# Four-branch hybrid sequence-mixing block with gated merge and output projection

A Trainium2 kernel in Tile, and a series of changes to it. Each change is traced through the code, then its result is given.

The kernel normalises 512 tokens of width 2048 and keeps the transposed result as float32r high and low halves in `hh` and `hl`; weight pieces split the same way stream through the three-slot tags "wr", "wh" and "wl" in the order of `build_sequence`, except that the last four put their halves in tag "m". Four branches run in turn, a state-space scan, a gated convolution, differential attention and sliding-window attention; each leaves eight `yh`/`yl` pairs, which `gates` multiplies with branch weights and sigmoid gates and adds into `merged`. TensorE accumulates in PSUM tags "acc", "tr", "s0", "s1" and "o", while ScalarE and VectorE evacuate the results and, with GpSimd, combine them in SBUF tags "t", "hd", "yh" and "yl"; tag "tb" holds attention bias loaded by DMA. A last phase multiplies `merged` by `w_out`, adds the residual and normalises. Semaphores are generated from the reads and writes of each tile, and a slot passes to a later tile of its tag once every accessor of the earlier tile is done.

## The inputs

The reference program's inputs, by name, type and shape:

~~~text
x: float32 [1, 512, 2048]
norm_w: float32 [1, 2048]
w_in: float32 [1, 2048, 20496]
diff_lambda: float32 [1, 4, 64]
diff_subln_w: float32 [1, 128]
swa_sinks: float32 [1, 16]
ssd_conv_w: float32 [1, 4, 1536]
ssd_conv_b: float32 [1, 1536]
ssd_dt_bias: float32 [1, 16]
ssd_a_log: float32 [1, 16]
ssd_d: float32 [1, 16]
ssd_norm_w: float32 [1, 1024]
conf_conv_w: float32 [1, 31, 1024]
conf_conv_b: float32 [1, 1024]
conf_ln_w: float32 [1, 1024]
conf_ln_b: float32 [1, 1024]
w_branch: float32 [1, 4, 1024, 2048]
w_out: float32 [1, 2048, 2048]
rel_bias: float32 [32, 24]
final_norm_w: float32 [2048]
~~~

## The kernel

This version passes the check below.

~~~python
import math
from contextlib import ExitStack
import numpy as np
import concourse.bass as bass
import concourse.tile as tile
from concourse import mybir
from concourse._compat import with_exitstack
from concourse.masks import make_identity, make_upper_triangular
F32 = mybir.dt.float32
F32R = mybir.dt.float32r
BF16 = mybir.dt.bfloat16
AF = mybir.ActivationFunctionType
ALU = mybir.AluOpType
AX = mybir.AxisListType
PSUM = bass.MemoryType.PSUM
DRAM = bass.MemoryType.DRAM
P = 128
S = 512
D = 2048
NT = S // P
KT = D // P
BW = 1024
NB = BW // P
EPS = 1e-6
BIG = -1e30
LAM_INIT = 0.8 - 0.6 * math.exp(-0.3 * 0)
AQ, AK, AV, AG = 0, 1024, 2048, 3072
BQ, BK, BV, BG = 4096, 5120, 5376, 5632
CX, CB, CC = 6656, 7680, 7936
CDT, CZ = 8192, 8208
DV, DGT, DG = 9232, 10256, 11280
MG = 12304
GLA = 4
DLAG = 2
PLA = 6
def build_sequence():
    seq = []
    def proj(col):
        for half in range(2):
            seq.append(("p", col, half))
    def gates(br):
        def gate(c):
            proj(MG + br * D + c * P)
        for c in range(GLA):
            gate(c)
        for c in range(KT):
            seq.append(("u", br, c))
            if c + GLA < KT:
                gate(c + GLA)
    for g in range(2):
        proj(CB + g * P)
        proj(CC + g * P)
        for j in range(4):
            proj(CX + (g * 4 + j) * P)
        for j in range(4):
            proj(CZ + (g * 4 + j) * P)
    gates(2)
    for c in range(NB + DLAG):
        if c < NB:
            proj(DV + c * P)
            proj(DGT + c * P)
        if c >= DLAG:
            proj(DG + (c - DLAG) * P)
    gates(3)
    for h in range(8):
        if h % 4 == 0:
            for k2 in range(KT // 2):
                seq.append(("v", AV + h * P, k2 * 2, 2, S))
        proj(AQ + h * P)
        proj(AK + h * P)
        proj(AG + h * P)
    gates(0)
    for j in range(2):
        proj(BK + j * P)
        proj(BV + j * P)
    for j in range(8):
        proj(BQ + j * P)
        proj(BG + j * P)
    gates(1)
    for eb in range(3):
        for k2 in range(KT // 2):
            seq.append(("o", eb * S, k2 * 2, 2, S))
    for eh in range(2):
        for k4 in range(KT // 4):
            seq.append(("o", 3 * S + eh * 256, k4 * 4, 4, 256))
    return seq
@with_exitstack
def hybrid_trunk(ctx, tc, x, norm_w, w_in, diff_lambda, diff_subln_w, swa_sinks, ssd_conv_w,
                 ssd_conv_b, ssd_dt_bias, ssd_a_log, ssd_d, ssd_norm_w, conf_conv_w, conf_conv_b,
                 conf_ln_w, conf_ln_b, w_branch, w_out, rel_bias, final_norm_w, onehot, ext, out,
                 dbg=None):
    nc = tc.nc
    V, A, G, T = nc.vector, nc.scalar, nc.gpsimd, nc.tensor
    const = ctx.enter_context(tc.tile_pool(name="const", bufs=1))
    hp = ctx.enter_context(tc.tile_pool(name="hp", bufs=4))
    mp = ctx.enter_context(tc.tile_pool(name="mp", bufs=4))
    yp = ctx.enter_context(tc.tile_pool(name="yp", bufs=NB))
    wp = ctx.enter_context(tc.tile_pool(name="wp", bufs=3))
    tp = ctx.enter_context(tc.tile_pool(name="tp", bufs=9))
    sp = ctx.enter_context(tc.tile_pool(name="sp", bufs=4))
    ps = ctx.enter_context(tc.tile_pool(name="ps", bufs=1, space=PSUM))
    dram = ctx.enter_context(tc.tile_pool(name="dram", bufs=1, space=DRAM))
    def acc_tile():
        return ps.tile([P, S], F32, tag="acc", bufs=3, name="acc")
    def tr_tile():
        return ps.tile([P, S], F32, tag="tr", bufs=2, name="tr")
    def s_tile(m):
        return ps.tile([P, S], F32, tag=f"s{m}", name=f"s{m}")
    def o_tile():
        return ps.tile([P, S], F32, tag="o", name="o")
    def tmp(n=S):
        return tp.tile([P, 544], F32, tag="t", name="t")[:, :n]
    def keep(tag):
        return yp.tile([P, S], F32, tag=tag, name="keep_" + tag)
    def hold(dt=F32):
        return tp.tile([P, S], dt, tag="hd", bufs=6, name="hd")
    def split(src, hi, lo):
        A.copy(hi, src)
        V.tensor_tensor(lo, src, hi.bitcast(F32), op=ALU.subtract)
    xt = []
    for t in range(NT):
        xx = mp.tile([P, D], F32, tag="m", name="xt")
        nc.sync.dma_start(xx, x[0, t * P:(t + 1) * P, :])
        xt.append(xx)
    nw4 = keep("yh")
    nc.scalar.dma_start(nw4[:4], bass.AP(norm_w.tensor, norm_w.offset, [[S, 4], [1, S]]))
    ident = const.tile([P, P], F32, name="ident")
    make_identity(nc, ident)
    mhalf = const.tile([P, 8], F32, name="mhalf")
    G.memset(mhalf, -0.5)
    tri = const.tile([P, P], F32, name="tri")
    anti = const.tile([P, P], F32, name="anti")
    ones = const.tile([P, P], F32, name="ones")
    rows = tmp(3 * P).rearrange("p (a b) -> p a b", a=3)
    def pow_rstd(dst, src, n, scale):
        u = sp.tile([P, 8], F32, tag="pw", name="pw")
        V.tensor_scalar(u[:, :n], src, scale, EPS, op0=ALU.mult, op1=ALU.add)
        G.tensor_tensor(dst, u[:, :n], mhalf[:, :n], op=ALU.pow)
    nwb = []
    for r in range(4):
        pt = tr_tile() if r % 2 == 0 else s_tile(r // 2)
        T.matmul(pt, lhsT=ident[:4, r:r + 1].to_broadcast([4, P]), rhs=nw4[:4, :], start=True, stop=True)
        w = keep("yh")
        A.copy(w, pt)
        nwb.append(w)
    hhq = [hp.tile([P, 4, S], F32R, tag="hh", name="hh") for _ in range(4)]
    hlq = [hp.tile([P, 4, S], F32R, tag="hl", name="hl") for _ in range(4)]
    hh = [hhq[k // 4][:, k % 4, :] for k in range(KT)]
    hl = [hlq[k // 4][:, k % 4, :] for k in range(KT)]
    ssq = const.tile([P, NT, 2], F32, name="ssq")
    sst = const.tile([P, NT], F32, name="sst")
    rst = const.tile([P, NT], F32, name="rst")
    banks = [acc_tile, acc_tile, acc_tile, lambda: s_tile(0), lambda: s_tile(1), tr_tile, tr_tile, o_tile]
    for t in range(NT):
        for c in range(2):
            junk = tp.tile([P, 1088], BF16, tag="t", name="junk")[:, :2 * S]
            A.activation(junk, xt[t][:, c * 2 * S:(c + 1) * 2 * S], AF.Square, accum_out=ssq[:, t, c:c + 1])
        V.tensor_tensor(sst[:, t:t + 1], ssq[:, t, 0:1], ssq[:, t, 1:2], op=ALU.add)
        pow_rstd(rst[:, t:t + 1], sst[:, t:t + 1], 1, 1.0 / D)
        dg = tmp(P)
        V.tensor_scalar(dg, ident, rst[:, t:t + 1], None, op0=ALU.mult)
        for c in range(4):
            xw = keep("yl")
            (G if c == 3 else V).tensor_tensor(xw, xt[t][:, c * S:(c + 1) * S], nwb[c], op=ALU.mult)
            pt = banks[(t * 4 + c) % 8]()
            for b in range(4):
                T.matmul(pt[:, b * P:(b + 1) * P], lhsT=xw[:, b * P:(b + 1) * P], rhs=dg, start=True, stop=True)
            ptv = pt.rearrange("p (k r) -> p k r", k=4)
            hi = hhq[c][:, :, t * P:(t + 1) * P]
            A.copy(hi, ptv)
            V.tensor_tensor(hlq[c][:, :, t * P:(t + 1) * P], ptv, hi.bitcast(F32), op=ALU.subtract)
    make_upper_triangular(nc, tri, 1.0, True)
    G.memset(anti, 0.0)
    G.affine_select(anti, anti, [[1, P]], ALU.not_equal, 1.0, base=-(P - 1), channel_multiplier=1)
    G.memset(ones, 1.0)
    def bcast_row(ap, n, name, src=None):
        t = const.tile([P, n], F32, name=name)
        G.dma_start(t, bass.AP(ap.tensor, ap.offset, [[0, P], [1, n]]))
        return t
    VR = [("cb", ssd_conv_b, 12), ("fb", conf_conv_b, 8), ("lw", conf_ln_w, 8),
          ("lb", conf_ln_b, 8), ("sn", ssd_norm_w, 8), ("sl", diff_subln_w, 1), ("cw", ssd_conv_w, 48)]
    base, off = 0, {}
    for nm, ap, n in VR:
        G.dma_start(rows[base:base + n, 0, :], bass.AP(ap.tensor, ap.offset, [[P, n], [1, P]]))
        off[nm] = base
        base += n
    NV = base
    for a in range(2):
        G.dma_start(rows[:124, 1 + a, :],
                    bass.AP(conf_conv_w.tensor, conf_conv_w.offset + a * 124 * P, [[P, 124], [1, P]]))
    cols = const.tile([P, NV + 248], F32, name="cols")
    pt = tr_tile()
    T.transpose(pt[:, :NV], rows[:NV, 0, :], ident[:NV, :NV])
    for a in range(2):
        T.transpose(pt[:, (a + 1) * P:(a + 1) * P + 124], rows[:124, 1 + a, :], ident[:124, :124])
    V.tensor_copy(cols[:, :NV], pt[:, :NV])
    for a in range(2):
        V.tensor_copy(cols[:, NV + a * 124:NV + (a + 1) * 124], pt[:, (a + 1) * P:(a + 1) * P + 124])
    def col(nm, i):
        return cols[:, off[nm] + i:off[nm] + i + 1]
    seq = build_sequence()
    w_in_v = w_in[0].rearrange("(k p) n -> p k n", p=P)
    w_br_v = w_branch[0].rearrange("b (k p) n -> b p k n", p=P)
    w_out_v = w_out[0].rearrange("(k p) n -> p k n", p=P)
    pieces = {}
    last_w = []
    state = {"made": 0, "used": 0}
    def make_piece(i):
        key = seq[i]
        late = False
        if key[0] == "p":
            _, a, b = key
            src, sh = w_in_v[:, b * 8:(b + 1) * 8, a:a + P], [P, 8, P]
        elif key[0] == "u":
            _, a, b = key
            src, sh = w_br_v[a, :, :, b * P:(b + 1) * P], [P, 8, P]
        else:
            _, e0, k0, nk, ne = key
            src, sh = (w_in_v if key[0] == "v" else w_out_v)[:, k0:k0 + nk, e0:e0 + ne], [P, nk, ne]
            late = key[0] == "o" and e0 == 3 * S + 256
        raw = wp.tile(sh, F32, tag="wr", name="wr")
        nc.sync.dma_start(raw, src)
        if late:
            if not last_w:
                for _ in range(4):
                    last_w.append(mp.tile([P, 2, 4, 256], F32R, tag="m", name="last_w"))
            hi, lo = last_w[key[2] // 4][:, 0], last_w[key[2] // 4][:, 1]
        else:
            hi = wp.tile(sh, F32R, tag="wh", name="wh")
            lo = wp.tile(sh, F32R, tag="wl", name="wl")
        A.copy(hi, raw)
        V.tensor_tensor(lo, raw, hi.bitcast(F32), op=ALU.subtract)
        pieces[i] = (hi, lo)
    def next_piece(key):
        i = state["used"]
        assert seq[i] == key, (seq[i], key)
        state["used"] += 1
        while state["made"] < min(len(seq), i + PLA + 1):
            make_piece(state["made"])
            state["made"] += 1
        return pieces.pop(i)
    def gemm(acc, keys, xs):
        n = 0
        last = len(keys) * 8 - 1
        for key in keys:
            wh, wl = next_piece(key)
            for k in range(8):
                xh, xl = xs[n]
                T.matmul(acc, lhsT=wh[:, k, :], rhs=xh, start=(n == 0), stop=False)
                T.matmul(acc, lhsT=wh[:, k, :], rhs=xl, start=False, stop=False)
                T.matmul(acc, lhsT=wl[:, k, :], rhs=xh, start=False, stop=(n == last))
                n += 1
    hx = list(zip(hh, hl))
    def proj(c):
        acc = acc_tile()
        gemm(acc, [("p", c, 0), ("p", c, 1)], hx)
        return acc
    def silu_of(acc, dst):
        sg = tmp()
        A.activation(sg, acc, AF.Sigmoid)
        V.tensor_tensor(dst, acc, sg, op=ALU.mult)
    merged = [None] * KT
    def gates(br, ys, first):
        sgs = {}
        def gate(c):
            acc = proj(MG + br * D + c * P)
            sg = hold()
            A.activation(sg, acc, AF.Sigmoid)
            sgs[c] = sg
        for c in range(GLA):
            gate(c)
        for c in range(KT):
            acc = acc_tile()
            gemm(acc, [("u", br, c)], ys)
            if first:
                if c % 4 == 0:
                    merged[c // 4] = mp.tile([P, 4, S], F32, tag="m", name="merged")
                V.tensor_tensor(merged[c // 4][:, c % 4, :], acc, sgs.pop(c), op=ALU.mult)
            else:
                u = tmp()
                V.tensor_tensor(u, acc, sgs.pop(c), op=ALU.mult)
                m = merged[c // 4][:, c % 4, :]
                G.tensor_tensor(m, m, u, op=ALU.add)
            if c + GLA < KT:
                gate(c + GLA)
    def y_pair():
        return (yp.tile([P, S], F32R, tag="yh", name="yh"), yp.tile([P, S], F32R, tag="yl", name="yl"))
    def dump(nm, ys):
        if dbg is not None and nm in dbg:
            for c, (hi, lo) in enumerate(ys):
                t = tmp()
                V.tensor_tensor(t, hi.bitcast(F32), lo.bitcast(F32), op=ALU.add)
                nc.sync.dma_start(dbg[nm][c * P:(c + 1) * P, :], t)
    def row_of_tokens(cols4):
        pt = tr_tile()
        for t in range(NT):
            T.matmul(pt[:, t * P:(t + 1) * P], lhsT=cols4[:, t:t + 1].to_broadcast([P, P]), rhs=ident,
                     start=True, stop=True)
        return pt
    alog = bcast_row(ssd_a_log, 16, "alog")
    dtb = bcast_row(ssd_dt_bias, 16, "dtb")
    drow = bcast_row(ssd_d, 16, "drow")
    neg_a = const.tile([P, 16], F32, name="neg_a")
    dcol = const.tile([P, 8], F32, name="dcol")
    dt = const.tile([P, 4, 16], F32, name="dt")
    acum = const.tile([P, 64], F32, name="acum")
    cdec = const.tile([P, 4, 16], F32, name="cdec")
    sdec = const.tile([P, 4, 16], F32, name="sdec")
    acum_d = dram.tile([64, P], F32, name="acum_d")
    def load_dt():
        raw = tmp(KT * 16).rearrange("p (k c) -> p k c", k=KT)
        G.dma_start(raw, w_in_v[:, :, CDT:CDT + 16])
        w = mp.tile([P, KT, P], F32R, tag="m", name="dtw")
        A.copy(w[:, :, 0:16], raw)
        V.tensor_tensor(w[:, :, 16:32], raw, w[:, :, 0:16].bitcast(F32), op=ALU.subtract)
        A.copy(w[:, :, 32:P].rearrange("p k (c n) -> p k c n", n=16), raw.unsqueeze(2).to_broadcast([P, KT, 6, 16]))
        return w
    def do_dt(w):
        acc = acc_tile()
        for k in range(KT):
            T.matmul(acc, lhsT=w[:, k, :], rhs=hh[k], start=(k == 0), stop=False)
            T.matmul(acc, lhsT=w[:, k, :], rhs=hl[k], start=False, stop=(k == KT - 1))
        draw = tmp()
        V.tensor_copy(draw[:32], acc[:32])
        pt = tr_tile()
        for t in range(NT):
            T.transpose(pt[:, t * 32:(t + 1) * 32], draw[:32, t * P:(t + 1) * P], ident[:32, :32])
        ptv = pt[:, :P].rearrange("p (t c) -> p t c", t=NT)
        lo = tmp(64).rearrange("p (t c) -> p t c", t=NT)
        V.tensor_copy(lo, ptv[:, :, 16:32])
        v = tmp(64).rearrange("p (t c) -> p t c", t=NT)
        V.tensor_tensor(v, ptv[:, :, 0:16], lo, op=ALU.add)
        V.tensor_tensor(v, v, dtb.unsqueeze(1).to_broadcast([P, NT, 16]), op=ALU.add)
        nabs = tmp(64).rearrange("p (t c) -> p t c", t=NT)
        V.tensor_scalar(nabs, v, -1.0, None, op0=ALU.mult)
        V.tensor_tensor(nabs, nabs, v, op=ALU.min)
        u = tmp(64).rearrange("p (t c) -> p t c", t=NT)
        A.activation(u, nabs, AF.Exp)
        den = tmp(64).rearrange("p (t c) -> p t c", t=NT)
        V.tensor_scalar(den, u, 2.0, None, op0=ALU.add)
        V.reciprocal(den, den)
        s1 = u
        V.tensor_tensor(s1, u, den, op=ALU.mult)
        s2 = den
        V.tensor_tensor(s2, s1, s1, op=ALU.mult)
        pl = nabs
        V.tensor_scalar(pl, s2, 2.0 / 17, 2.0 / 15, op0=ALU.mult, op1=ALU.add)
        for n in (13, 11, 9, 7, 5, 3, 1):
            V.tensor_tensor(pl, pl, s2, op=ALU.mult)
            V.tensor_scalar(pl, pl, 2.0 / n, None, op0=ALU.add)
        V.tensor_tensor(pl, pl, s1, op=ALU.mult)
        V.tensor_scalar(v, v, 0.0, None, op0=ALU.max)
        V.tensor_tensor(dt, v, pl, op=ALU.add)
        A.activation(neg_a, alog, AF.Exp)
        V.tensor_scalar(neg_a, neg_a, -1.0, None, op0=ALU.mult)
        da = tmp(64).rearrange("p (t c) -> p t c", t=NT)
        V.tensor_tensor(da, dt, neg_a.unsqueeze(1).to_broadcast([P, NT, 16]), op=ALU.mult)
        daf = da.rearrange("p t c -> p (t c)")
        pt = tr_tile()
        T.matmul(pt[:, 0:64], lhsT=tri, rhs=daf, start=True, stop=True)
        T.matmul(pt[:, 64:128], lhsT=ones, rhs=daf, start=True, stop=True)
        V.tensor_copy(acum, pt[:, 0:64])
        A.activation(cdec.rearrange("p t c -> p (t c)"), pt[:, 64:128], AF.Exp)
        sd = sdec.rearrange("p t c -> p (t c)")
        V.tensor_tensor(sd, pt[:, 64:128], acum, op=ALU.subtract)
        A.activation(sd, sd, AF.Exp)
        pt = tr_tile()
        T.transpose(pt[:64, :P], acum, ident)
        at = tmp(P)
        V.tensor_copy(at[:64], pt[:64, :P])
        G.dma_start(acum_d, at[:64])
        dv = drow.rearrange("p (c h) -> p c h", h=2)
        for hf in range(2):
            V.tensor_copy(dcol[hf * 64:(hf + 1) * 64, :], dv[hf * 64:(hf + 1) * 64, :, hf])
    def conv4(acc, ch, dst):
        pad = tmp(S + 3)
        G.memset(pad[:, 0:3], 0.0)
        A.copy(pad[:, 3:], acc)
        c = tmp()
        V.tensor_scalar(c, pad[:, 0:S], col("cw", ch), col("cb", ch), op0=ALU.mult, op1=ALU.add)
        for j in range(1, 4):
            V.scalar_tensor_tensor(c, pad[:, j:j + S], col("cw", j * 12 + ch), c, op0=ALU.mult, op1=ALU.add)
        sg = tmp()
        A.activation(sg, c, AF.Sigmoid)
        V.tensor_tensor(dst, c, sg, op=ALU.mult)
    ys_c = []
    dtw = load_dt()
    for g in range(2):
        bT, cT = tmp(), tmp()
        conv4(proj(CB + g * P), 8 + g, bT)
        conv4(proj(CC + g * P), 10 + g, cT)
        xT = []
        for j in range(4):
            xj = keep("yh")
            conv4(proj(CX + (g * 4 + j) * P), g * 4 + j, xj)
            xT.append(xj)
        if g == 0:
            do_dt(dtw)
        dtg = dt[:, :, g * 8:(g + 1) * 8]
        xdt = mp.tile([P, NT, S], F32, tag="m", name="xdt")
        xdec = mp.tile([P, NT, S], F32, tag="m", name="xdec")
        for j in range(4):
            pt = tr_tile()
            for t in range(NT):
                T.transpose(pt[:, t * P:(t + 1) * P], xT[j][:, t * P:(t + 1) * P], ident)
            V.tensor_tensor(xdt[:, :, j * P:(j + 1) * P].rearrange("p t (h d) -> p t h d", h=2),
                            pt.rearrange("p (t h d) -> p t h d", t=NT, h=2),
                            dtg[:, :, 2 * j:2 * j + 2].unsqueeze(3).to_broadcast([P, NT, 2, 64]), op=ALU.mult)
        for t in range(NT - 1):
            G.tensor_tensor(xdec[:, t, :].rearrange("p (h d) -> p h d", h=8),
                            xdt[:, t, :].rearrange("p (h d) -> p h d", h=8),
                            sdec[:, t, g * 8:(g + 1) * 8].unsqueeze(2).to_broadcast([P, 8, 64]), op=ALU.mult)
        btok = tmp(3 * P)
        pt = tr_tile()
        for t in range(NT - 1):
            T.transpose(pt[:, t * P:(t + 1) * P], bT[:, t * P:(t + 1) * P], ident)
        A.copy(btok, pt[:, :3 * P])
        prev = [None] * NT
        for t in range(NT - 1):
            st = s_tile(t % 2)
            T.matmul(st, lhsT=btok[:, t * P:(t + 1) * P], rhs=xdec[:, t, :], start=True, stop=True)
            pv = tmp()
            if t == 0:
                V.tensor_copy(pv, st)
            else:
                V.tensor_tensor(pv.rearrange("p (h d) -> p h d", h=8),
                                prev[t].rearrange("p (h d) -> p h d", h=8),
                                cdec[:, t, g * 8:(g + 1) * 8].unsqueeze(2).to_broadcast([P, 8, 64]), op=ALU.mult)
                V.tensor_tensor(pv, pv, st, op=ALU.add)
            prev[t + 1] = pv
        sz = []
        for j in range(4):
            z = keep("yl")
            silu_of(proj(CZ + (g * 4 + j) * P), z)
            sz.append(z)
        for t in range(NT):
            se = mp.tile([P, 2, 8, P], F32, tag="m", name="se")
            row = se[:, 1]
            G.dma_start(row, bass.AP(acum_d.tensor, acum_d.offset + (t * 16 + g * 8) * P,
                                     [[0, P], [P, 8], [1, P]]))
            for h in range(8):
                i = t * 16 + g * 8 + h
                V.tensor_scalar(se[:, 0, h, :], row[:, h, :], acum[:, i:i + 1], 0.0,
                                op0=ALU.subtract, op1=ALU.min)
            A.activation(se[:, 0], se[:, 0], AF.Exp)
            pc = tr_tile()
            T.matmul(pc[:, :P], lhsT=bT[:, t * P:(t + 1) * P], rhs=cT[:, t * P:(t + 1) * P],
                     start=True, stop=True)
            cbm = tmp(P)
            V.tensor_tensor(cbm, pc[:, :P], tri, op=ALU.mult)
            V.tensor_tensor(se[:, 0], se[:, 0], cbm.unsqueeze(1).to_broadcast([P, 8, P]), op=ALU.mult)
            if t > 0:
                A.activation(row, row, AF.Exp)
                G.tensor_tensor(row, row, cT[:, t * P:(t + 1) * P].unsqueeze(1).to_broadcast([P, 8, P]),
                                op=ALU.mult)
            po = o_tile()
            for h in range(8):
                j, hf = h // 2, h % 2
                o = po[hf * 64:(hf + 1) * 64, j * P:(j + 1) * P]
                T.matmul(o, lhsT=xdt[:, t, h * 64:(h + 1) * 64], rhs=se[:, 0, h, :],
                         start=True, stop=(t == 0))
                if t > 0:
                    T.matmul(o, lhsT=prev[t][:, h * 64:(h + 1) * 64], rhs=row[:, h, :],
                             start=False, stop=True)
            for j in range(4):
                xj = xT[j][:, t * P:(t + 1) * P]
                V.scalar_tensor_tensor(xj, xj, dcol[:, g * 4 + j:g * 4 + j + 1], po[:, j * P:(j + 1) * P],
                                       op0=ALU.mult, op1=ALU.add)
        sqs = tmp()
        for j in range(4):
            V.tensor_tensor(xT[j], xT[j], sz[j], op=ALU.mult)
            if j == 0:
                A.activation(sqs, xT[j], AF.Square)
            else:
                sq = tmp()
                A.activation(sq, xT[j], AF.Square)
                G.tensor_tensor(sqs, sqs, sq, op=ALU.add)
        pt = tr_tile()
        for t in range(NT):
            T.matmul(pt[:, t:t + 1], lhsT=sqs[:, t * P:(t + 1) * P], rhs=ones[:, 0:1], start=True, stop=True)
        rs = sp.tile([P, 8], F32, tag="rs", name="rs")
        pow_rstd(rs[:, :4], pt[:, :4], 4, 1.0 / 512)
        rb = row_of_tokens(rs)
        for j in range(4):
            y = tmp()
            V.scalar_tensor_tensor(y, xT[j], col("sn", g * 4 + j), rb, op0=ALU.mult, op1=ALU.mult)
            yh, yl = y_pair()
            split(y, yh, yl)
            ys_c.append((yh, yl))
    dump("c", ys_c)
    gates(2, ys_c, True)
    cv, sgd = [], []
    csum = hold()
    for c in range(NB + DLAG):
        if c < NB:
            vacc = proj(DV + c * P)
            gacc = proj(DGT + c * P)
            pad = tmp(S + 30)
            G.memset(pad[:, 0:30], 0.0)
            sg = tmp()
            A.activation(sg, gacc, AF.Sigmoid)
            V.tensor_tensor(pad[:, 30:], vacc, sg, op=ALU.mult)
            y = keep("yl")
            V.tensor_scalar(y, pad[:, 0:S], cols[:, NV + c:NV + c + 1], col("fb", c), op0=ALU.mult, op1=ALU.add)
            for j in range(1, 31):
                V.scalar_tensor_tensor(y, pad[:, j:j + S], cols[:, NV + j * 8 + c:NV + j * 8 + c + 1], y,
                                       op0=ALU.mult, op1=ALU.add)
            if c == 0:
                G.tensor_copy(csum, y)
            else:
                G.tensor_tensor(csum, csum, y, op=ALU.add)
            cv.append(y)
        if c >= DLAG:
            sg = keep("yh")
            silu_of(proj(DG + (c - DLAG) * P), sg)
            sgd.append(sg)
    pm = s_tile(0)
    T.matmul(pm, lhsT=ones, rhs=csum, start=True, stop=True)
    mean = tmp()
    A.activation(mean, pm, AF.Copy, scale=1.0 / BW)
    for c in range(NB):
        (G if c % 3 == 2 else V).tensor_tensor(cv[c], cv[c], mean, op=ALU.subtract)
        if c == 0:
            A.activation(csum, cv[c], AF.Square)
        else:
            sq = tmp()
            A.activation(sq, cv[c], AF.Square)
            V.tensor_tensor(csum, csum, sq, op=ALU.add)
    pt = tr_tile()
    for t in range(NT):
        T.matmul(pt[:, t:t + 1], lhsT=csum[:, t * P:(t + 1) * P], rhs=ones[:, 0:1], start=True, stop=True)
    rs = sp.tile([P, 8], F32, tag="rs", name="rs")
    pow_rstd(rs[:, :4], pt[:, :4], 4, 1.0 / BW)
    rb = row_of_tokens(rs)
    rbs = hold()
    A.copy(rbs, rb)
    ys_d = []
    for c in range(NB):
        u = tmp()
        V.tensor_tensor(u, cv[c], rbs, op=ALU.mult)
        s2 = tmp()
        A.activation(s2, u, AF.Sigmoid, bias=col("lb", c), scale=col("lw", c))
        A.activation(u, u, AF.Identity, bias=col("lb", c), scale=col("lw", c))
        G.tensor_tensor(s2, s2, sgd[c], op=ALU.mult)
        V.tensor_tensor(u, u, s2, op=ALU.mult)
        yh, yl = y_pair()
        split(u, yh, yl)
        ys_d.append((yh, yl))
    dump("d", ys_d)
    gates(3, ys_d, False)
    rel = const.tile([P, 24], F32, name="rel")
    G.dma_start(rel[:32], rel_bias)
    G.dma_start(rel[32:34], ext)
    vec_d = dram.tile([24, 640], F32, name="vec_d")
    for a in range(2):
        n = 512 if a == 0 else 128
        oh = tmp(n)
        G.dma_start(oh[:34], onehot[:, a * 512:a * 512 + n])
        pt = tr_tile()
        T.matmul(pt[:24, :n], lhsT=rel[:34], rhs=oh[:34], start=True, stop=True)
        vb = tmp(n)
        V.tensor_copy(vb[:24], pt[:24, :n])
        G.dma_start(vec_d[:, a * 512:a * 512 + n], vb[:24])
    def reversed_blocks(ap):
        (ps_, pn), (st, _) = ap.ap
        return bass.AP(ap.tensor, ap.offset + st * (P - 1), [[ps_, pn], [st * P, NT], [-st, P]])
    def halves(m):
        return slice(m * 64, (m + 1) * 64), slice((1 - m) * 64, (2 - m) * 64)
    def queries(acc, at):
        qs = []
        for m in range(2):
            own, other = halves(at[m])
            q = tmp()
            A.activation(q[own].rearrange("p (t r) -> p t r", t=NT), reversed_blocks(acc[halves(m)[0]]),
                         AF.Copy, scale=0.125)
            t = hold(F32R)
            A.copy(t[own], q[own])
            V.tensor_tensor(t[other], q[own], t[own].bitcast(F32), op=ALU.subtract)
            qs.append(t)
        return qs
    def keys(acc, kk, klo):
        k = tmp()
        A.copy(k, acc)
        for m in range(2):
            own, other = halves(m)
            A.copy(kk[m][own], k[own])
            G.tensor_scalar(kk[m][other], k[own], 1.0, None, op0=ALU.mult)
            V.tensor_tensor(klo[own], k[own], kk[m][own].bitcast(F32), op=ALU.subtract)
    def scores(dst, qs, at, i, kk, klo, k0, n):
        own = halves(at)[0]
        T.matmul(dst[:, :n], lhsT=qs[:, i * P:(i + 1) * P], rhs=kk[:, k0:k0 + n], start=True, stop=False)
        T.matmul(dst[:, :n], lhsT=qs[own, i * P:(i + 1) * P], rhs=klo[own, k0:k0 + n], start=False, stop=True)
    def toeplitz(dst, head, start, n):
        G.dma_start(dst, bass.AP(vec_d.tensor, vec_d.offset + head * 640 + start, [[1, P], [1, n]]))
    dl = tmp(256)
    G.dma_start(dl, bass.AP(diff_lambda.tensor, diff_lambda.offset, [[0, P], [1, 256]]))
    dlv = dl.rearrange("p (m a d) -> p m a d", m=2, a=2)
    lp = tmp(128).rearrange("p (m d) -> p m d", m=2)
    V.tensor_tensor(lp, dlv[:, :, 0, :], dlv[:, :, 1, :], op=ALU.mult)
    l2 = const.tile([P, 2], F32, name="l2")
    V.tensor_reduce(l2, lp, axis=AX.X, op=ALU.add)
    A.activation(l2, l2, AF.Exp)
    nlam = const.tile([P, 1], F32, name="nlam")
    V.tensor_tensor(nlam, l2[:, 1:2], l2[:, 0:1], op=ALU.subtract)
    V.tensor_scalar(nlam, nlam, -LAM_INIT, None, op0=ALU.add)
    slw = const.tile([P, 1], F32, name="slw")
    V.tensor_scalar(slw, col("sl", 0), 1.0 - LAM_INIT, None, op0=ALU.mult)
    ys_a = []
    for h in range(8):
        tb = tp.tile([P, S], F32, tag="tb", bufs=2, name="tb")
        toeplitz(tb, h, 0, S)
        if h % 4 == 0:
            accs = [banks[t]() for t in (0, 1, 2, 5)]
            for k2 in range(KT // 2):
                wh, wl = next_piece(("v", AV + h * P, k2 * 2, 2, S))
                for b in range(2):
                    k = k2 * 2 + b
                    for t in range(NT):
                        xh, xl = (hx[k][i][:, t * P:(t + 1) * P] for i in range(2))
                        T.matmul(accs[t], lhsT=xh, rhs=wh[:, b, :], start=(k == 0), stop=False)
                        T.matmul(accs[t], lhsT=xh, rhs=wl[:, b, :], start=False, stop=False)
                        T.matmul(accs[t], lhsT=xl, rhs=wh[:, b, :], start=False, stop=(k == KT - 1))
            vtoks = [keep("yh") for _ in range(4)]
            for t in range(NT):
                for e in range(4):
                    vd, vs = vtoks[e][:, t * P:(t + 1) * P], accs[t][:, e * P:(e + 1) * P]
                    if t % 2 == 0:
                        A.copy(vd, vs)
                    else:
                        V.tensor_copy(vd, vs)
        vtok = vtoks[h % 4]
        qs = queries(proj(AQ + h * P), (0, 1))
        kk, klo = [hold(F32R), hold(F32R)], hold(F32R)
        keys(proj(AK + h * P), kk, klo)
        sg = keep("yl")
        silu_of(proj(AG + h * P), sg)
        po = o_tile()
        ss = sp.tile([P, 8], F32, tag="ss", name="ss")
        for i in range(NT):
            n = (i + 1) * P
            mx = sp.tile([P, 2], F32, tag="mx", name="mx")
            sm = sp.tile([P, 2], F32, tag="sm", name="sm")
            pr = []
            for m in range(2):
                pm = s_tile(m)
                scores(pm, qs[m], m, i, kk[m], klo, 0, max(n, 256))
                p = tmp()
                V.tensor_tensor_reduce(p[:, :n], pm[:, :n], tb[:, (3 - i) * P:(3 - i) * P + n], 1.0, -3e38,
                                       ALU.add, ALU.max, mx[:, m:m + 1])
                pr.append(p)
            V.tensor_scalar(mx, mx, -1.0, None, op0=ALU.mult)
            for m in range(2):
                A.activation(pr[m][:, :n], pr[m][:, :n], AF.Exp, bias=mx[:, m:m + 1],
                             accum_out=sm[:, m:m + 1])
            V.reciprocal(sm, sm)
            V.tensor_tensor(sm[:, 1:2], sm[:, 1:2], nlam, op=ALU.mult)
            V.tensor_scalar(pr[1][:, :n], pr[1][:, :n], sm[:, 1:2], None, op0=ALU.mult)
            V.scalar_tensor_tensor(pr[0][:, :n], pr[0][:, :n], sm[:, 0:1], pr[1][:, :n],
                                   op0=ALU.mult, op1=ALU.add)
            pt = tr_tile()
            for b in range(i + 1):
                T.transpose(pt[:, b * P:(b + 1) * P], pr[0][:, b * P:(b + 1) * P], ident)
            aT = tmp()
            A.copy(aT[:, :n], pt[:, :n])
            for b in range(i + 1):
                T.matmul(po[:, i * P:(i + 1) * P], lhsT=aT[:, b * P:(b + 1) * P],
                         rhs=vtok[:, b * P:(b + 1) * P], start=(b == 0), stop=(b == i))
        on = tmp()
        for i in range(NT):
            A.activation(on[:, i * P:(i + 1) * P], po[:, i * P:(i + 1) * P], AF.Square,
                         accum_out=ss[:, i:i + 1])
        rs = sp.tile([P, 8], F32, tag="rs", name="rs")
        pow_rstd(rs[:, :4], ss[:, :4], 4, 1.0 / P)
        V.tensor_tensor(on.rearrange("p (t e) -> p t e", t=NT), po.rearrange("p (t e) -> p t e", t=NT),
                        rs[:, :4].unsqueeze(2).to_broadcast([P, NT, P]), op=ALU.mult)
        pt = tr_tile()
        for t in range(NT):
            T.matmul(pt[:, t * P:(t + 1) * P], lhsT=on[:, t * P:(t + 1) * P], rhs=anti, start=True, stop=True)
        y = tmp()
        V.scalar_tensor_tensor(y, pt, slw, sg, op0=ALU.mult, op1=ALU.mult)
        yh, yl = y_pair()
        split(y, yh, yl)
        ys_a.append((yh, yl))
    dump("a", ys_a)
    gates(0, ys_a, False)
    sink = bcast_row(swa_sinks, 16, "sink")
    kd, vt = [], []
    for j in range(2):
        kk, klo = [yp.tile([P, S], F32R, tag="yh", name="kk") for _ in range(2)], hold(F32R)
        keys(proj(BK + j * P), kk, klo)
        kd += [(kk[m], klo) for m in range(2)]
        vT = tmp()
        A.copy(vT, proj(BV + j * P))
        pt = tr_tile()
        for t in range(NT):
            T.transpose(pt[:, t * P:(t + 1) * P], vT[:, t * P:(t + 1) * P], ident)
        vk = keep("yh")
        A.copy(vk, pt)
        vt.append(vk)
    ys_b = []
    for j in range(8):
        tb = tp.tile([P, S], F32, tag="tb", bufs=2, name="tb")
        for m in range(2):
            toeplitz(tb[:, m * 256:(m + 1) * 256], 8 + 2 * j + m, 256, 256)
        kv = j // 2
        at = kv % 2
        qs = queries(proj(BQ + j * P), (at, at))
        sg = keep("yl")
        silu_of(proj(BG + j * P), sg)
        (kk, klo), vk, vo = kd[kv], vt[kv // 2], at * 64
        po = o_tile()
        for n in range(NT):
            nb = 1 if n == 0 else 2
            nk = nb * P
            k0 = (n + 1 - nb) * P
            mx = sp.tile([P, 2], F32, tag="mx", name="mx")
            sm = sp.tile([P, 2], F32, tag="sm", name="sm")
            es = sp.tile([P, 2], F32, tag="es", name="es")
            p = tmp()
            for m in range(2):
                pm = s_tile(m)
                scores(pm, qs[m], at, n, kk, klo, min(k0, 256), 256)
                V.tensor_tensor_reduce(p[:, m * 256:m * 256 + nk], pm[:, :nk],
                                       tb[:, (m + 1) * 256 - nk:(m + 1) * 256], 1.0, -3e38,
                                       ALU.add, ALU.max, mx[:, m:m + 1])
            V.tensor_tensor(mx, mx, sink[:, 2 * j:2 * j + 2], op=ALU.max)
            V.tensor_tensor(es, sink[:, 2 * j:2 * j + 2], mx, op=ALU.subtract)
            V.tensor_scalar(mx, mx, -1.0, None, op0=ALU.mult)
            for m in range(2):
                pp = p[:, m * 256:m * 256 + nk]
                A.activation(pp, pp, AF.Exp, bias=mx[:, m:m + 1], accum_out=sm[:, m:m + 1])
            A.activation(es, es, AF.Exp)
            V.tensor_tensor(sm, sm, es, op=ALU.add)
            V.reciprocal(sm, sm)
            for m in range(2):
                pp = p[:, m * 256:m * 256 + nk]
                V.tensor_scalar(pp, pp, sm[:, m:m + 1], None, op0=ALU.mult)
            pt = tr_tile()
            for m in range(2):
                for b in range(nb):
                    T.matmul(pt[:, (m * nb + b) * P:(m * nb + b + 1) * P],
                             lhsT=p[:, m * 256 + b * P:m * 256 + (b + 1) * P], rhs=anti, start=True, stop=True)
            pT = tmp()
            A.copy(pT[:, :2 * nk], pt[:, :2 * nk])
            for m in range(2):
                for b in range(nb):
                    kb = k0 // P + b
                    T.matmul(po[m * 64:(m + 1) * 64, n * P:(n + 1) * P],
                             lhsT=vk[:, kb * P + vo:kb * P + vo + 64],
                             rhs=pT[:, (m * nb + b) * P:(m * nb + b + 1) * P],
                             start=(b == 0), stop=(b == nb - 1))
        y = tmp()
        V.tensor_tensor(y, po, sg, op=ALU.mult)
        yh, yl = y_pair()
        split(y, yh, yl)
        ys_b.append((yh, yl))
    dump("b", ys_b)
    gates(1, ys_b, False)
    fw = []
    for eb in range(4):
        f = tmp()
        G.dma_start(f, bass.AP(final_norm_w.tensor, final_norm_w.offset + eb * S, [[0, P], [1, S]]))
        fw.append(f)
    mq = []
    for q in range(4):
        mq.append((hp.tile([P, 4, S], F32R, tag="hh", name="mh"), hp.tile([P, 4, S], F32R, tag="hl", name="ml")))
    for c in range(KT):
        split(merged[c // 4][:, c % 4, :], mq[c // 4][0][:, c % 4, :], mq[c // 4][1][:, c % 4, :])
    fs = const.tile([P, NT, 5], F32, name="fs")
    res = {}
    def out_mms(acc, k, t, wh, wl):
        mh = mq[k // 4][0][:, k % 4, t * P:(t + 1) * P]
        ml = mq[k // 4][1][:, k % 4, t * P:(t + 1) * P]
        T.matmul(acc, lhsT=mh, rhs=wh, start=(k == 0), stop=False)
        T.matmul(acc, lhsT=mh, rhs=wl, start=False, stop=False)
        T.matmul(acc, lhsT=ml, rhs=wh, start=False, stop=(k == KT - 1))
    def out_block(acc, t, eb, e1, n, i):
        r = res[t, eb][:, e1:e1 + n]
        V.tensor_tensor(r, r, acc, op=ALU.add)
        j = tmp(n)
        A.activation(j, r, AF.Square, accum_out=fs[:, t, i:i + 1])
        G.tensor_tensor(r, r, fw[eb][:, e1:e1 + n], op=ALU.mult)
    for eb in range(4):
        for t in range(NT):
            r = keep("yh" if t < 2 else "yl")
            nc.scalar.dma_start(r, x[0, t * P:(t + 1) * P, eb * S:(eb + 1) * S])
            res[t, eb] = r
    for eb in range(3):
        accs = [banks[(eb % 2) * 4 + t]() for t in range(NT)]
        for k2 in range(KT // 2):
            wh, wl = next_piece(("o", eb * S, k2 * 2, 2, S))
            for b in range(2):
                for t in range(NT):
                    out_mms(accs[t], k2 * 2 + b, t, wh[:, b, :], wl[:, b, :])
        for t in range(NT):
            out_block(accs[t], t, eb, 0, S, eb)
    accs = [banks[4 + t]() for t in range(NT)]
    for k4 in range(KT // 4):
        wh, wl = next_piece(("o", 3 * S, k4 * 4, 4, 256))
        for b in range(4):
            for t in range(NT):
                out_mms(accs[t][:, :256], k4 * 4 + b, t, wh[:, b, :], wl[:, b, :])
    for t in range(NT):
        out_block(accs[t][:, :256], t, 3, 0, 256, 3)
    ws = [next_piece(("o", 3 * S + 256, k4 * 4, 4, 256)) for k4 in range(KT // 4)]
    for t in range(NT):
        acc = banks[t]()
        for k in range(KT):
            out_mms(acc[:, :256], k, t, ws[k // 4][0][:, k % 4, :], ws[k // 4][1][:, k % 4, :])
        out_block(acc[:, :256], t, 3, 256, 256, 4)
        fq = sp.tile([P, 1], F32, tag="fq", name="fq")
        fr = sp.tile([P, 1], F32, tag="fr", name="fr")
        V.tensor_reduce(fq, fs[:, t, :], axis=AX.X, op=ALU.add)
        pow_rstd(fr, fq, 1, 1.0 / D)
        for eb in range(4):
            r = res[t, eb]
            if eb % 2 == 0:
                A.activation(r, r, AF.Copy, scale=fr)
            else:
                V.tensor_scalar(r, r, fr, None, op0=ALU.mult)
            (nc.sync if eb % 2 else nc.scalar).dma_start(out[0, t * P:(t + 1) * P, eb * S:(eb + 1) * S], r)
_INS = ["x", "norm_w", "w_in", "diff_lambda", "diff_subln_w", "swa_sinks", "ssd_conv_w", "ssd_conv_b",
        "ssd_dt_bias", "ssd_a_log", "ssd_d", "ssd_norm_w", "conf_conv_w", "conf_conv_b", "conf_ln_w",
        "conf_ln_b", "w_branch", "w_out", "rel_bias", "final_norm_w"]
_OUTS = [((1, 512, 2048), "float32")]
def shape_constants():
    buckets, exact, far = 32, 16, 128
    oh = np.zeros((34, 640), np.float32)
    for v in range(640):
        d = 511 - v
        if d < 0:
            oh[32, v] = 1.0
            continue
        if d < exact:
            b = d
        else:
            b = min(exact + int(math.log(d / exact) / math.log(far / exact) * (buckets - exact)), buckets - 1)
        oh[b, v] = 1.0
        if d >= 128:
            oh[33, v] = 1.0
    ext = np.zeros((2, 24), np.float32)
    ext[0, :] = BIG
    ext[1, 8:] = BIG
    return {"onehot": oh, "ext": ext}
def kernel(**inputs):
    import concourse.bacc as _bacc
    from concourse.bass_utils import run_bass_kernel_spmd as _run
    nc = _bacc.Bacc("TRN2", target_bir_lowering=False, num_devices=1)
    arrays, args = {}, []
    given = {n: np.ascontiguousarray(inputs[n]) for n in _INS}
    given.update(shape_constants())
    for name, a in given.items():
        arrays[f"in_{name}_dram"] = a
        args.append(nc.dram_tensor(f"in_{name}_dram", a.shape, mybir.dt.from_np(a.dtype), kind="ExternalInput").ap())
    for i, (shape, dtype) in enumerate(_OUTS):
        dt = mybir.dt.from_np(np.dtype(dtype))
        args.append(nc.dram_tensor(f"out_{i}_dram", shape, dt, kind="ExternalOutput").ap())
    with tile.TileContext(nc) as tc:
        hybrid_trunk(tc, *args)
    r = _run(nc, [arrays], core_ids=[0])
    return r.results[0]["out_0_dram"]
~~~

## The check

Each version is built for the chip and then run in the instruction-level simulator with its race detector on. The run must end, and the outputs must be finite and agree with the reference within bounds. A version can fail by a data race (a PSUM bank conflict among them), a semaphore race, a deadlock, NaN or inf, wrong values, a read of memory that it has not written, or a refusal by the build. The simulator fills memory that was never written with NaN and refuses most reads of bytes that still belong to an earlier tile. Tile gives a tile its slot at its first write; tiles of one tag take their slots in the order in which the code first writes them, while other ready work may be reordered; a deadlock over slots is found when the kernel is built.

## Change 1, to the kernel above

~~~diff
--- before.py
+++ after.py
@@ -131,7 +131,7 @@
     tri = const.tile([P, P], F32, name="tri")
     anti = const.tile([P, P], F32, name="anti")
     ones = const.tile([P, P], F32, name="ones")
-    rows = tmp(3 * P).rearrange("p (a b) -> p a b", a=3)
+    rows = const.tile([P, 3, P], F32, name="rows")
     def pow_rstd(dst, src, n, scale):
         u = sp.tile([P, 8], F32, tag="pw", name="pw")
         V.tensor_scalar(u[:, :n], src, scale, EPS, op0=ALU.mult, op1=ALU.add)
@@ -592,10 +592,10 @@
         T.matmul(dst[:, :n], lhsT=qs[own, i * P:(i + 1) * P], rhs=klo[own, k0:k0 + n], start=False, stop=True)
     def toeplitz(dst, head, start, n):
         G.dma_start(dst, bass.AP(vec_d.tensor, vec_d.offset + head * 640 + start, [[1, P], [1, n]]))
-    dl = tmp(256)
+    dl = const.tile([P, 256], F32, name="dl")
     G.dma_start(dl, bass.AP(diff_lambda.tensor, diff_lambda.offset, [[0, P], [1, 256]]))
     dlv = dl.rearrange("p (m a d) -> p m a d", m=2, a=2)
-    lp = tmp(128).rearrange("p (m d) -> p m d", m=2)
+    lp = const.tile([P, 2, 64], F32, name="lp")
     V.tensor_tensor(lp, dlv[:, :, 0, :], dlv[:, :, 1, :], op=ALU.mult)
     l2 = const.tile([P, 2], F32, name="l2")
     V.tensor_reduce(l2, lp, axis=AX.X, op=ALU.add)
~~~

The change moves three scratch tiles, `rows`, `dl` and `lp`, from the rotating tag "t" of `tp` to tiles of their own in the single-buffered `const` pool. Two things are to be checked: whether every read of `rows`, `dl` and `lp` still follows the DMA or instruction that fills it, and whether all SBUF pools together, with `const` so enlarged, fit in a partition.

The `VR` loop's DMAs fill `rows[0:93, 0, :]` and two more fill `rows[:124, 1 + a, :]`; the three `T.transpose` calls read exactly those ranges. One DMA fills `dl`, `V.tensor_tensor` turns it into `lp`, and `V.tensor_reduce` reads `lp`. Each reader depends on the writer of its tile, and a `const` tile is never handed on, so the first place holds.

Per partition, with every tile padded to 32 bytes, `const` holds 5,216 bytes without the three tiles. Adding 1,536 for `rows`, 1,024 for `dl` and 512 for `lp` makes 8,288. The nine "t" slots of 2,176 bytes stay, so nothing is given back. `hp` takes 65,536, `mp` 32,768, `yp` 32,768, `wp` 36,864 and `tp` 35,968, which brings the sum to 212,192.

The Trainium skill's page "SBUF — State Buffer" leaves 208 KiB, 212,992 bytes, after the descriptor scratch. At most 800 bytes remain for `sp`, the last SBUF pool. Its eight tags with four slots of 32 bytes need 1,024, so `sp` cannot be placed.

Verdict: the build refuses it.

Result: the version was refused by the build.

~~~text
ValueError: Not enough space for pool "sp" with 1 kb per partition, max_allocated=0 in MemoryType.SB. There was 0.625 kb per partition left
  Pool allocated at kernel.py:100
  line 859, in kernel: hybrid_trunk(tc, *args)
~~~

## Change 2, to the kernel above

~~~diff
--- before.py
+++ after.py
@@ -113,7 +113,7 @@
     def keep(tag):
         return yp.tile([P, S], F32, tag=tag, name="keep_" + tag)
     def hold(dt=F32):
-        return tp.tile([P, S], dt, tag="hd", bufs=6, name="hd")
+        return tp.tile([P, S], dt, tag="hd", bufs=7, name="hd")
     def split(src, hi, lo):
         A.copy(hi, src)
         V.tensor_tensor(lo, src, hi.bitcast(F32), op=ALU.subtract)
~~~

The change raises the slot count of tag "hd", from which `hold` takes its tiles, from six to seven. Two things are to be checked: whether the SBUF pools together still fit in a partition with one more [P, S] slot in `tp`, and whether each `hold` tile, among them `csum`, `klo` and the gates' `sg`, keeps its slot until its last read.

Per partition, with tiles padded to 32 bytes, `const` takes 5,216 bytes, `hp` 65,536, `mp` 32,768, `yp` 32,768, `wp` 36,864 and `sp` 1,024. In `tp`, nine "t" slots of 2,176, seven "hd" slots of 2,048 and two "tb" slots of 2,048 make 38,016. The sum is 212,192. The Trainium skill's page "SBUF — State Buffer" gives 224 KiB less 16 KiB of descriptor scratch, 212,992, so the pools fit.

In `gates`, four `sg` tiles are ahead and `gate(c + GLA)` comes only after `sgs.pop(c)` is used, so program order needs four. The convolution branch holds `csum` and `rbs`. A differential head holds two `queries` tiles, two of `kk` and `klo`, five. The sliding-window loop holds two `klo` and two `queries` tiles, four; the first `klo` is read through `j` = 3, the second through `j` = 7.

No need exceeds seven, and a slot passes on only when all accessors of its tile are done. Each tile therefore keeps its slot to its last read, and no first write in "hd" waits for a reader behind it.

Verdict: it passes the check.

Result: the version passed the check.

## Change 3, to the kernel above

~~~diff
--- before.py
+++ after.py
@@ -592,10 +592,10 @@
         T.matmul(dst[:, :n], lhsT=qs[own, i * P:(i + 1) * P], rhs=klo[own, k0:k0 + n], start=False, stop=True)
     def toeplitz(dst, head, start, n):
         G.dma_start(dst, bass.AP(vec_d.tensor, vec_d.offset + head * 640 + start, [[1, P], [1, n]]))
-    dl = tmp(256)
+    dl = const.tile([P, 256], F32, name="dl")
     G.dma_start(dl, bass.AP(diff_lambda.tensor, diff_lambda.offset, [[0, P], [1, 256]]))
     dlv = dl.rearrange("p (m a d) -> p m a d", m=2, a=2)
-    lp = tmp(128).rearrange("p (m d) -> p m d", m=2)
+    lp = const.tile([P, 2, 64], F32, name="lp")
     V.tensor_tensor(lp, dlv[:, :, 0, :], dlv[:, :, 1, :], op=ALU.mult)
     l2 = const.tile([P, 2], F32, name="l2")
     V.tensor_reduce(l2, lp, axis=AX.X, op=ALU.add)
~~~

The change gives `dl` and `lp`, the scratch tiles of the lambda computation, places of their own in `const` instead of slots of tag "t". Two things are to be checked: whether the two added `const` tiles leave the SBUF pools within a partition's capacity, and whether the product into `lp` and the reduction into `l2` remain ordered after the DMA that fills `dl`.

`dl` takes 256 floats, 1,024 bytes per partition, and `lp` 2 × 64 floats, 512 bytes. With them `const` grows from 5,216 to 6,752. The other pools keep their sizes: `hp` 65,536, `mp` 32,768, `yp` 32,768, `wp` 36,864, `tp` 35,968 and `sp` 1,024. The sum is 211,680 bytes against about 208 KiB usable, so all SBUF pools are placed.

`G.dma_start(dl, ...)` writes all 256 columns on all 128 partitions. `dlv` is a view of the same tile, so `V.tensor_tensor(lp, dlv[:, :, 0, :], dlv[:, :, 1, :], op=ALU.mult)` is a read of `dl` and waits for the DMA's completion. Its two [P, 2, 64] inputs cover `dl` and its output covers `lp`.

`V.tensor_reduce(l2, lp, ...)` reads `lp` on the same engine; that read-after-write is tracked on the tile too, and the generated semaphores order it. Each tile is written once, and both sit in a pool with one buffer per name, so no later tile takes their bytes. `l2` is computed from complete data.

Verdict: it passes the check.

Result: the version passed the check.

## Change 4, to the kernel above

~~~diff
--- before.py
+++ after.py
@@ -131,7 +131,7 @@
     tri = const.tile([P, P], F32, name="tri")
     anti = const.tile([P, P], F32, name="anti")
     ones = const.tile([P, P], F32, name="ones")
-    rows = tmp(3 * P).rearrange("p (a b) -> p a b", a=3)
+    rows = const.tile([P, 3, P], F32, name="rows")
     def pow_rstd(dst, src, n, scale):
         u = sp.tile([P, 8], F32, tag="pw", name="pw")
         V.tensor_scalar(u[:, :n], src, scale, EPS, op0=ALU.mult, op1=ALU.add)
@@ -620,15 +620,14 @@
                         T.matmul(accs[t], lhsT=xh, rhs=wh[:, b, :], start=(k == 0), stop=False)
                         T.matmul(accs[t], lhsT=xh, rhs=wl[:, b, :], start=False, stop=False)
                         T.matmul(accs[t], lhsT=xl, rhs=wh[:, b, :], start=False, stop=(k == KT - 1))
-            vtoks = [keep("yh") for _ in range(4)]
+            vtok = []
             for t in range(NT):
-                for e in range(4):
-                    vd, vs = vtoks[e][:, t * P:(t + 1) * P], accs[t][:, e * P:(e + 1) * P]
-                    if t % 2 == 0:
-                        A.copy(vd, vs)
-                    else:
-                        V.tensor_copy(vd, vs)
-        vtok = vtoks[h % 4]
+                vv = keep("yh")
+                if t % 2 == 0:
+                    A.copy(vv, accs[t])
+                else:
+                    V.tensor_copy(vv, accs[t])
+                vtok.append(vv)
         qs = queries(proj(AQ + h * P), (0, 1))
         kk, klo = [hold(F32R), hold(F32R)], hold(F32R)
         keys(proj(AK + h * P), kk, klo)
@@ -664,7 +663,7 @@
             A.copy(aT[:, :n], pt[:, :n])
             for b in range(i + 1):
                 T.matmul(po[:, i * P:(i + 1) * P], lhsT=aT[:, b * P:(b + 1) * P],
-                         rhs=vtok[:, b * P:(b + 1) * P], start=(b == 0), stop=(b == i))
+                         rhs=vtok[b][:, (h % 4) * P:(h % 4 + 1) * P], start=(b == 0), stop=(b == i))
         on = tmp()
         for i in range(NT):
             A.activation(on[:, i * P:(i + 1) * P], po[:, i * P:(i + 1) * P], AF.Square,
~~~

The change moves `rows` into `const` and stores the V projection as one tile per token block, `vtok[b]`, instead of one per head. Two things are to be checked: whether `vtok[b][:, (h % 4) * P:(h % 4 + 1) * P]` holds the block the attention matmul needs, and whether the eight "yh" slots cover the `vtok` tiles and the `ys_a` high halves live together.

`accs[t]` holds token block t in its partitions and four heads in its 512 columns. `vv` copies it whole, so `vtok[b][:, (h % 4) * P:(h % 4 + 1) * P]` is token block b of head h, the block that `aT` of block b needs. The index is right.

Tag "yh" has eight slots. After `h` = 3 the high halves of heads 0 to 3 hold four, because `gates(0, ys_a, False)` reads them. At `h` = 4 the new `vtok` tiles take the other four. Each carries columns of heads 4 to 7, so none is released before the attention matmuls of `h` = 7.

Head 4's `A.copy(hi, src)` then needs a ninth slot and waits. Its `lo`, in tag "yl", reads `hi` and waits. Tiles of one tag are first written in code order, so head 5's `sg = keep("yl")` waits behind that `lo`. Head 5's `y = tmp()` reads `sg`, and head 6's `q = tmp()` stands behind that `y` in tag "t". Heads 6 and 7 never read `vtok`, the four slots never free, and the circle is closed.

Verdict: it deadlocks.

Result: the version deadlocked.

~~~text
DeadlockException: Deadlock detected!
Tile yh_9627 (needed by I-9629, InstTensorCopy from kernel.py::118) is waiting for a slot of tag 'yh' (without tag= or offset=, a tile's tag is its name) of pool 'yp' (bufs=8); all of that tag's slots are held by keep_yh_9284, keep_yh_9286, keep_yh_9288, keep_yh_9290, yh_8011, yh_8352, yh_8693, yh_9034.
Tile tb_12492 (needed by I-12493, InstDMACopy from kernel.py::594) is waiting for a slot of tag 'tb' (without tag= or offset=, a tile's tag is its name) of pool 'tp' (bufs=2); all of that tag's slots are held by tb_10313, tb_9972.
Tile acc_10118 (needed by I-10125, InstMatmult from kernel.py::249) is waiting for a slot of tag 'acc' (without tag= or offset=, a tile's tag is its name) of pool 'ps' (bufs=3); all of that tag's slots are held by acc_10048, acc_9777, acc_9974.
[cut]
~~~

## Change 5, on top of change 3

~~~diff
--- before.py
+++ after.py
@@ -113,7 +113,7 @@
     def keep(tag):
         return yp.tile([P, S], F32, tag=tag, name="keep_" + tag)
     def hold(dt=F32):
-        return tp.tile([P, S], dt, tag="hd", bufs=6, name="hd")
+        return tp.tile([P, S], dt, tag="hd", bufs=7, name="hd")
     def split(src, hi, lo):
         A.copy(hi, src)
         V.tensor_tensor(lo, src, hi.bitcast(F32), op=ALU.subtract)
@@ -131,7 +131,7 @@
     tri = const.tile([P, P], F32, name="tri")
     anti = const.tile([P, P], F32, name="anti")
     ones = const.tile([P, P], F32, name="ones")
-    rows = tmp(3 * P).rearrange("p (a b) -> p a b", a=3)
+    rows = const.tile([P, 3, P], F32, name="rows")
     def pow_rstd(dst, src, n, scale):
         u = sp.tile([P, 8], F32, tag="pw", name="pw")
         V.tensor_scalar(u[:, :n], src, scale, EPS, op0=ALU.mult, op1=ALU.add)
@@ -607,7 +607,7 @@
     V.tensor_scalar(slw, col("sl", 0), 1.0 - LAM_INIT, None, op0=ALU.mult)
     ys_a = []
     for h in range(8):
-        tb = tp.tile([P, S], F32, tag="tb", bufs=2, name="tb")
+        tb = hold()
         toeplitz(tb, h, 0, S)
         if h % 4 == 0:
             accs = [banks[t]() for t in (0, 1, 2, 5)]
@@ -620,15 +620,14 @@
                         T.matmul(accs[t], lhsT=xh, rhs=wh[:, b, :], start=(k == 0), stop=False)
                         T.matmul(accs[t], lhsT=xh, rhs=wl[:, b, :], start=False, stop=False)
                         T.matmul(accs[t], lhsT=xl, rhs=wh[:, b, :], start=False, stop=(k == KT - 1))
-            vtoks = [keep("yh") for _ in range(4)]
+            vtok = []
             for t in range(NT):
-                for e in range(4):
-                    vd, vs = vtoks[e][:, t * P:(t + 1) * P], accs[t][:, e * P:(e + 1) * P]
-                    if t % 2 == 0:
-                        A.copy(vd, vs)
-                    else:
-                        V.tensor_copy(vd, vs)
-        vtok = vtoks[h % 4]
+                vv = keep("yh")
+                if t % 2 == 0:
+                    A.copy(vv, accs[t])
+                else:
+                    V.tensor_copy(vv, accs[t])
+                vtok.append(vv)
         qs = queries(proj(AQ + h * P), (0, 1))
         kk, klo = [hold(F32R), hold(F32R)], hold(F32R)
         keys(proj(AK + h * P), kk, klo)
@@ -664,7 +663,7 @@
             A.copy(aT[:, :n], pt[:, :n])
             for b in range(i + 1):
                 T.matmul(po[:, i * P:(i + 1) * P], lhsT=aT[:, b * P:(b + 1) * P],
-                         rhs=vtok[:, b * P:(b + 1) * P], start=(b == 0), stop=(b == i))
+                         rhs=vtok[b][:, (h % 4) * P:(h % 4 + 1) * P], start=(b == 0), stop=(b == i))
         on = tmp()
         for i in range(NT):
             A.activation(on[:, i * P:(i + 1) * P], po[:, i * P:(i + 1) * P], AF.Square,
@@ -699,7 +698,7 @@
         vt.append(vk)
     ys_b = []
     for j in range(8):
-        tb = tp.tile([P, S], F32, tag="tb", bufs=2, name="tb")
+        tb = hold()
         for m in range(2):
             toeplitz(tb[:, m * 256:(m + 1) * 256], 8 + 2 * j + m, 256, 256)
         kv = j // 2
~~~

The change moves `rows` into `const`, takes `tb` from `hold` with seven "hd" slots, and stores V per token block in `vtok`. Two things are to be checked: whether the "hd" slots cover `tb`, the `queries` tiles, `kk` and `klo` live together, and whether each "yh" tile of `vtok` and `ys_a` can get a slot when first written.

Head `h` takes six "hd" tiles: `tb`, two from `queries`, two in `kk`, and `klo`. Their last readers are that head's `scores` matmuls and `V.tensor_tensor_reduce`. Seven slots hold the six and leave one for the next head's `tb`, so this tag closes no circle of its own.

Tag "yh" has eight slots. The pairs of heads 0 to 3 keep four until `gates(0, ys_a, False)`. At `h` = 4 four new `vv` tiles take the rest. The attention matmul reads a 128-column slice of `vtok[b]` for every head from 4 to 7, so all four stay occupied until `h` = 7 has read them.

Head 4's `split(y, yh, yl)` first runs `A.copy(hi, src)`, which needs a ninth slot. Its `lo` reads `hi` and cannot be written either. First writes within a tag follow code order: head 5's `keep("yl")` waits behind that `lo`, head 5's `y` waits for its `sg`, and head 6's `q = tmp()` waits behind that `y` in "t". Without `q` heads 6 and 7 never read `vtok`, so no "yh" slot returns.

Verdict: it deadlocks.

Result: the version deadlocked.

~~~text
DeadlockException: Deadlock detected!
Tile yh_9627 (needed by I-9629, InstTensorCopy from kernel.py::118) is waiting for a slot of tag 'yh' (without tag= or offset=, a tile's tag is its name) of pool 'yp' (bufs=8); all of that tag's slots are held by keep_yh_9284, keep_yh_9286, keep_yh_9288, keep_yh_9290, yh_8011, yh_8352, yh_8693, yh_9034.
Tile acc_10118 (needed by I-10125, InstMatmult from kernel.py::249) is waiting for a slot of tag 'acc' (without tag= or offset=, a tile's tag is its name) of pool 'ps' (bufs=3); all of that tag's slots are held by acc_10048, acc_9777, acc_9974.
Tile wh_10007 (needed by I-10009, InstTensorCopy from kernel.py::231) is waiting for a slot of tag 'wh' (without tag= or offset=, a tile's tag is its name) of pool 'wp' (bufs=3); all of that tag's slots are held by wh_9780, wh_9810, wh_9977.
[cut]
~~~

## Change 6, to the kernel above

~~~diff
--- before.py
+++ after.py
@@ -699,7 +699,7 @@
         vt.append(vk)
     ys_b = []
     for j in range(8):
-        tb = tp.tile([P, S], F32, tag="tb", bufs=2, name="tb")
+        tb = hold()
         for m in range(2):
             toeplitz(tb[:, m * 256:(m + 1) * 256], 8 + 2 * j + m, 256, 256)
         kv = j // 2
~~~

The change takes `tb` of the sliding-window loop from `hold`, whose tag "hd" has six slots, instead of from the two-slot tag "tb". Two things are to be checked: whether six "hd" slots cover both `klo` tiles, `tb` and the two `queries` tiles across successive `j`, and whether both `toeplitz` halves of `tb` are written before `V.tensor_tensor_reduce` reads them.

Two `klo` tiles are written before the loop. `kd[kv]` with `kv = j // 2` reads the first through `j` = 3 and the second through `j` = 7. Each `j` adds `tb` and two `queries` tiles, so one `j` needs at most five of the six "hd" slots and the sixth can take `tb` of the next `j`. The following `queries` tiles wait for `tb` and the `queries` tiles of `j`, whose last readers are the `scores` matmuls and reductions of `j`. Those need no later "hd" tile. In "yh" one wait looks ahead: `hi` of `j` = 6 finds all slots taken until the `scores` of `j` = 7 have read `kk`. The "hd" tiles of `j` = 7 wait only for reads of `j` = 6 and before, which do not need that `hi`, so the wait ends. The two "tb" slots remain for the differential loop, so pool sizes stay as they were.

`toeplitz` writes columns 0:256 for `m` = 0 and 256:512 for `m` = 1. `V.tensor_tensor_reduce` reads `tb[:, (m + 1) * 256 - nk:(m + 1) * 256]` with `nk` 128 or 256: columns 128:256 or 0:256, then 384:512 or 256:512. Each range lies inside one DMA's half, and the read depends on that DMA's completion. A new `tb` takes its slot only after the former tile's accessors are done.

Verdict: it passes the check.

Result: the version passed the check.
